# A change to a kernel

A Trainium2 kernel in raw Bass. Each change is traced through the code before it is run; then its result is given, and at the end why.

## The inputs

From the reference program:

~~~python
D_MODEL = 1024
BATCH = 1
SEQ = 2048
DEPTH = 2
BLOCK = 128
MLA_HEADS = 6
MLA_Q_RANK = 192
MLA_KV_RANK = 128
MLA_NOPE = 64
MLA_ROPE = 32
MLA_V = 64
DIFF_HEADS = 4
DIFF_QK = 32
DIFF_V = 64
SWA_HEADS = 6
SWA_KV_HEADS = 2
SWA_DIM = 64
WINDOW = 128
W_MLA = MLA_HEADS * MLA_V
W_DIFF = DIFF_HEADS * DIFF_V
W_SWA = SWA_HEADS * SWA_DIM
D_MIX = W_MLA + W_DIFF + W_SWA
IN_SIZES = (MLA_Q_RANK, MLA_KV_RANK, MLA_ROPE,
            DIFF_HEADS * 2 * DIFF_QK, DIFF_HEADS * 2 * DIFF_QK, W_DIFF,
            W_SWA, SWA_KV_HEADS * SWA_DIM, SWA_KV_HEADS * SWA_DIM,
            D_MIX)
D_IN = sum(IN_SIZES)
REL_BUCKETS = 32
REL_MAX_DIST = 128
BIAS_HEADS = DIFF_HEADS + SWA_HEADS
ROPE_THETA = 10000.0
DEEPNORM_ALPHA = (2 * DEPTH) ** 0.25
DEEPNORM_BETA = (8 * DEPTH) ** -0.25
kernel_name = "hymba_style_mla_diff_swa_encoder"
_drawn_inputs = setup_inputs
def setup_inputs(seed: int = 0) -> dict:
    key = jax.random.key(seed)
    ks = jax.random.split(key, 14)
    f32 = jnp.float32
    nrm = lambda k, shape, sc: jax.random.normal(k, shape, f32) * sc
    return {
        "x": nrm(ks[0], (BATCH, SEQ, D_MODEL), 1.0),
        "w_in": nrm(ks[1], (DEPTH, D_MODEL, D_IN), D_MODEL ** -0.5),
        "mla_q_norm": 1.0 + nrm(ks[2], (DEPTH, MLA_Q_RANK), 0.02),
        "mla_kv_norm": 1.0 + nrm(ks[3], (DEPTH, MLA_KV_RANK), 0.02),
        "mla_w_uq": nrm(ks[4], (DEPTH, MLA_Q_RANK, MLA_HEADS * (MLA_NOPE + MLA_ROPE)), MLA_Q_RANK ** -0.5),
        "mla_w_ukv": nrm(ks[5], (DEPTH, MLA_KV_RANK, MLA_HEADS * (MLA_NOPE + MLA_V)), MLA_KV_RANK ** -0.5),
        "diff_lambda": nrm(ks[6], (DEPTH, 4, DIFF_QK), 0.1),
        "diff_subln": 1.0 + nrm(ks[7], (DEPTH, DIFF_V), 0.02),
        "swa_sink": nrm(ks[8], (DEPTH, SWA_HEADS), 0.5),
        "rel_bias": nrm(ks[9], (REL_BUCKETS, BIAS_HEADS), 0.3),
        "w_out": nrm(ks[10], (DEPTH, D_MIX, D_MODEL), DEEPNORM_BETA * D_MIX ** -0.5),
        "ln_g": 1.0 + nrm(ks[11], (DEPTH, D_MODEL), 0.02),
        "ln_b": nrm(ks[12], (DEPTH, D_MODEL), 0.02),
    }
def setup_inputs(seed=0):
    import zlib
    import numpy as np
    out = dict(_drawn_inputs(seed))
    spreads = {}
    factors = {'mla_q_norm': 8.0,
     'mla_kv_norm': 8.0,
     'mla_w_uq': 3.834,
     'mla_w_ukv': 3.647,
     'diff_lambda': 8.0,
     'diff_subln': 8.0,
     'swa_sink': 64.0,
     'rel_bias': 4.791}
    for name, (base, spread) in spreads.items():
        noise = np.random.default_rng([zlib.crc32(name.encode()), seed]).standard_normal(out[name].shape)
        drawn = base * np.exp(spread * noise) if base else spread * noise
        out[name] = __import__('jax').numpy.asarray(drawn.astype(out[name].dtype))
    for name, factor in factors.items():
        out[name] = (out[name] * factor).astype(out[name].dtype)
    return out
~~~

## The kernel

This version passes the check below. Parts that the changes do not touch are left out, as marked.

~~~python
import math
from contextlib import ExitStack
import numpy as np
import concourse.bass as bass
from concourse import mybir
ALU = mybir.AluOpType
ACT = mybir.ActivationFunctionType
F32 = mybir.dt.float32
F32R = mybir.dt.float32r
AX = mybir.AxisListType
ds = bass.ds
DEPTH = 2
SEQ = 2048
D = 1024
P = 128
KD = D // P
NB = SEQ // P
CH = 512
NCH = SEQ // CH
MLA_HEADS, Q_RANK, KV_RANK, NOPE, ROPE, DV = 6, 192, 128, 64, 32, 64
DIFF_HEADS, DIFF_QK = 4, 32
SWA_HEADS, SWA_KV, SWA_DIM, WINDOW = 6, 2, 64, 128
GRP = SWA_HEADS // SWA_KV
D_MIX = (MLA_HEADS + DIFF_HEADS + SWA_HEADS) * DV
REL_BUCKETS, REL_MAX_DIST = 32, 128
# ... lines 26 to 39 left out
O_ROWS, SUMS = 4, 4
def lam_init(layer):
    return 0.8 - 0.6 * math.exp(-0.3 * layer)
def build(nc, x, w_in, w_lat, w_val, q_norm, kv_norm, w_uq, w_uk, w_uv, lam_vecs, subln, sink, rel_bias,
# ... lines 44 to 60 left out
    with ExitStack() as top:
        ident = top.enter_context(nc.sbuf_tensor("ident", [P, P], F32))
        ident_r = top.enter_context(nc.sbuf_tensor("ident_r", [P, P], F32R))
        ones = top.enter_context(nc.sbuf_tensor("ones", [P, P], F32))
        psum = top.enter_context(nc.psum_tensor("psum", [P, 8, 512], F32))
# ... lines 66 to 87 left out
    def sem(n):
        used.append(nc.alloc_semaphore(f"{name}_{n}"))
        return used[-1]
# ... lines 91 to 97 left out
def carried(shared, layer, ahead):
    nc = shared[0]
    sb = lambda n, shape, dt=F32: ahead.enter_context(nc.sbuf_tensor(f"carry{layer}_{n}", shape, dt))
    GROUP = 3 * P
# ... lines 102 to 160 left out
def input_projection(shared, layer, carry, c_ident, x, w_in, w_lat, w_val, q_norm, kv_norm, w_uq, w_uk, w_uv, c_rope, c_rope_tok,
                     raw_d, split_d, mq_d, mk_d, kr_d, v_d):
    nc, top, ident, ident_r, ones, psum = shared
    ctx, sb, sem, two = stage(shared, f"in{layer}")
    GROUP = 3 * P
    HALF, HB = SEQ // 2, NB // 2
# ... lines 167 to 169 left out
    QW, KW = MLA_HEADS * (NOPE + 2 * ROPE), MLA_HEADS * DV
    WSLOTS, SLOTS = 2, 3
    XT, LAT, VAL, CT, USE = 0, 2, 3, 4, 5
# ... lines 173 to 202 left out
    slot_of, stored_before, totals_ = {}, {}, [0] * SLOTS
    for n, (job, stores) in enumerate(order):
        slot_of[job], stored_before[job] = n % SLOTS, totals_[n % SLOTS]
# ... lines 206 to 220 left out
    with ctx:
# ... lines 222 to 244 left out
        GROUPS = [(wl_hi, wl_lo, w_lat, 0, 0), (wl_hi, wl_lo, w_lat, 1, 1), (wv_hi, wv_lo, w_val, 0, 2),
# ... lines 246 to 292 left out
        with nc.Block() as block:
# ... lines 294 to 468 left out
            def _(pe):
# ... lines 470 to 485 left out
                def latent(c, part):
                    pe.wait_ge(c_lo_ready, 4 * (c + 1))
                    for n in USE_PARTS[part]:
# ... lines 489 to 493 left out
                        if kind == "value":
                            for i, (p, w) in enumerate(((0, ukv_hi), (1, ukv_hi), (0, ukv_lo))):
                                last = nc.tensor.matmul(use_bank(u)[:, 0:KW], c_turned[:, p, 2, at * P:(at + 1) * P],
                                                        w[:, 1, :], start=(i == 0), stop=(i == 2))
                        else:
# ... lines 499 to 504 left out
                            for i, (w, p, (wb, cb, rows)) in enumerate(terms):
                                last = nc.tensor.matmul(use_bank(u), w[0:rows, wb, col:col + P], c_turned[0:rows, p, cb, :],
                                                        start=(i == 0), stop=(i == len(terms) - 1))
                        last.then_inc(use_psum, 1)
                def tile(g):
                    t, s = g % N_TILES, g % WSLOTS
                    pe.wait_ge(w_lo_ready, g + 1)
                    old = g - ring(g)
# ... lines 513 to 521 left out
                    for ch in range(2):
                        for k in range(KD):
                            for n, (w, xt) in enumerate(((w_hi, x_hi), (w_hi, x_lo), (w_lo, x_hi))):
                                last = nc.tensor.matmul(psum[:, tile_slot(g) + ch, :], w[:, s, k, :],
# ... lines 526 to 547 left out
                for hf in range(2):
                    for b in range(hf * HB, (hf + 1) * HB):
# ... lines 550 to 579 left out
                        for a in range(3):
                            last = nc.tensor.transpose(psum[:, CT, a * P:(a + 1) * P], c_tok[:, b % 2, a * P:(a + 1) * P],
# ... lines 582 to 598 left out
            def _(act):
# ... lines 600 to 605 left out
                def latent(c, part):
                    def high(kind, n):
# ... lines 608 to 610 left out
                        if kind == "turn":
# ... lines 612 to 614 left out
                            src = rot_a[rows, :]
                        else:
                            u = c * NU + use_at[kind, n]
                            act.wait_ge(use_psum, u + 1)
                            src = use_bank(u)
# ... lines 620 to 641 left out
                def group(n):
                    hi, lo, src, part, piece = GROUPS[n]
# ... lines 644 to 709 left out
            def _(dve):
# ... lines 711 to 715 left out
                def latent(c):
# ... lines 717 to 735 left out
                    first, second = slice(0, 2 * ROPE), slice(2 * ROPE, P)
# ... lines 737 to 740 left out
                def group(n):
                    hi, lo, src, part, piece = GROUPS[n]
# ... lines 743 to 835 left out
def latent_attention(shared, layer, tables, carry, lam_vecs, split_d, band_d, side_d, block_d,
                     mq_d, mk_d, kr_d, v_d, o_d):
    nc, top, ident, ident_r, ones, psum = shared
    ctx, sb, sem, two = stage(shared, f"mla{layer}")
    K, H = NOPE + ROPE, MLA_HEADS
    HALF = SEQ // 2
    UNITS, STEPS = 2 * H, 2 * H * NB
    QB = HALF // P
    LEAD, LAG, RING = 4, 2, 6
    S0, A0, PV, AUX = 0, 4, 6, 7
    Z_AT, M_AT, T_AT = 5, NB - LEAD + 1, 8
    DRAIN = Z_AT + 1
    LAST, PIECES = UNITS - 1, 8
    carry, carry_sems = carry
    o_out, q_rest, k_rest, row_max, neg_max, m_rows = (
        carry[n] for n in ("o_out", "q_rest", "k_rest", "row_max", "neg_max", "m_rows"))
    o_stored = [carry_sems[f"o_stored{b}"] for b in range(2)]
    swept, maxed, negated, m_turned, m_copied = (
        carry_sems[n] for n in ("swept", "maxed", "negated", "m_turned", "m_copied"))
    with ctx:
        q_a, k_a, q_b, k_b = ([carry[n], sb(n, [P, SEQ], F32R)] for n in ("q_a", "k_a", "q_b", "k_b"))
        v_op = sb("v_op", [P, 2, NB, DV])
        probs = sb("probs", [P, RING, HALF])
        sum_pool = sb("sum_pool", [P, 2, HALF])
        o_raw = sb("o_raw", [P, 2, CH])
        v_loaded = two("v_loaded")
        a_loaded, s_loaded, m_loaded = ([carry_sems[n], sem(f"{n}1")] for n in ("a_loaded", "s_loaded", "m_loaded"))
        scored, exped, pool_added, pv_done, pv_copied, z_psum, o_ready = (
            sem(n) for n in ("scored", "exped", "pool_added", "pv_done", "pv_copied", "z_psum", "o_ready"))
        inverted, dve_added = sem("inverted"), sem("dve_added")
# ... lines 866 to 894 left out
        with nc.Block() as block:
            @block.sync
            def _(sp):
# ... lines 898 to 905 left out
                def store(u):
                    h, c = u // 2, u % 2
                    sp.wait_ge(o_ready, PIECES * (u + 1))
                    dst = o_d[h * DV:(h + 1) * DV, c * HALF:(c + 1) * HALF].rearrange("d (a n) -> a d n", n=CH)
# ... lines 910 to 957 left out
            def _(pe):
# ... lines 959 to 989 left out
                def rest(s):
# ... lines 991 to 997 left out
                    for a in range(2):
                        rows = slice(a * NOPE, a * NOPE + ROPE + 1)
                        last = nc.tensor.matmul(psum[:, S0 + 2 * (s % 2) + a, :], k_rest[rows, kb * P:(kb + 1) * P],
                                                q_rest[rows, h % 2, c, :], start=False, stop=True)
                    last.then_inc(scored, 1)
                def product(s):
                    u, kb = s // NB, s % NB
                    b = u // 2 % 2
                    if kb == 0:
                        pe.wait_ge(v_loaded[b], 16 * (u // 4 + 1))
                        if u >= 1:
                            pe.wait_ge(pv_copied, u)
                    pe.wait_ge(exped, s + 1)
                    for a in range(2):
                        last = nc.tensor.matmul(psum[a * DV:(a + 1) * DV, PV, :], v_op[:, b, kb, :],
                                                probs[:, s % RING, a * CH:(a + 1) * CH],
                                                start=(kb == 0), stop=(kb == NB - 1))
                    last.then_inc(pv_done, 1)
                def total(u):
# ... lines 1017 to 1019 left out
                    if u >= 1:
                        pe.wait_ge(o_ready, PIECES * u)
                    if u + 1 < UNITS:
                        pe.wait_ge(m_copied, u + 2)
                    for a in range(2):
                        last = nc.tensor.matmul(psum[a * DV:(a + 1) * DV, AUX, :], ones[:, 0:DV],
                                                sum_pool[:, u % 2, a * CH:(a + 1) * CH], start=True, stop=True)
                    last.then_inc(z_psum, 1)
                for s in range(STEPS + DRAIN):
                    u, kb = s // NB, s % NB
                    if s < STEPS:
                        scores(s)
                        if tables and s == T_AT:
                            pe.wait_ge(t_loaded, 16 * 9)
                            pe.wait_ge(m_copied, 1)
                            nc.tensor.matmul(psum[0:BIAS_HEADS, AUX, 0:REL_W], table[:, :], onehot[:, :], start=True,
                                             stop=True).then_inc(rel_psum, 1)
                        if kb == M_AT and u + 1 < UNITS:
# ... lines 1038 to 1050 left out
            def _(act):
                def shift(u):
                    act.wait_ge(m_turned, u + 1)
                    nc.scalar.activation(m_rows[:, u % 2, :], psum[0:QB, AUX, 0:P], ACT.Copy).then_inc(m_copied, 1)
# ... lines 1055 to 1061 left out
                def raw_out(u):
                    act.wait_ge(pv_done, NB * (u + 1))
                    if u >= 2:
                        act.wait_ge(o_ready, PIECES * (u - 1))
                    nc.scalar.activation(o_raw[:, u % 2, :], psum[:, PV, :], ACT.Copy).then_inc(pv_copied, 1)
                for s in range(STEPS + LAG + 1):
# ... lines 1068 to 1070 left out
                    if s < STEPS:
                        act.wait_ge(scored, s + 1)
                        if s >= RING:
                            old = s - RING
                            act.wait_ge(pv_done, old + 1)
                            act.wait_ge(pool_added, added_with(old))
                            if old // NB == LAST:
                                act.wait_ge(dve_added, max(old % NB, 1))
                        nc.scalar.activation(probs[:, s % RING, :].rearrange("p (a n) -> p a n", n=CH),
                                             psum[:, S0 + 2 * (s % 2):S0 + 2 * (s % 2) + 2, :], ACT.Exp, scale=MLA_SCALE
                                             ).then_inc(exped, 1)
                    if kb == M_AT and u + 1 < UNITS:
                        shift(u + 1)
                    if tables and s == T_AT:
                        act.wait_ge(rel_psum, 1)
                        nc.scalar.activation(by_rel[:, :], psum[0:BIAS_HEADS, AUX, 0:REL_W], ACT.Copy, scale=scales[:, 0:1]
                                             ).then_inc(rel_ready, 1)
                    if tables and NB <= s < NB + 4 * DIFF_HEADS + 4 and s % 2 == 0:
                        n = (s - NB) // 2
                        h, at = n // 2, n % 2 * HALF
                        src, dst = (side_b[:, h, :], side_d[h]) if h < DIFF_HEADS else (blocks[:, :], block_d)
# ... lines 1092 to 1094 left out
                        nc.scalar.activation(side[:, n % 2, :].rearrange("p (b n) -> p b n", n=P),
                                             src[:, n % 2 * QB:(n % 2 + 1) * QB].unsqueeze(2).broadcast_to([32, QB, P]),
                                             ACT.Copy).then_inc(side_ready, 1)
                        act.wait_ge(side_ready, n + 1)
                        act.dma_start(dst[:, at:at + HALF], side[:, n % 2, :].bitcast(F32)).then_inc(side_stored[n % 2], 16)
            @block.gpsimd
            def _(pool):
                done = 0
                for u in range(UNITS):
                    mine = slice(0, CH if u == LAST else HALF)
                    acc = sum_pool[:, u % 2, mine]
                    if u >= 2:
                        pool.wait_ge(z_psum, u - 1)
                    for n, kb in enumerate(range(1, NB)):
                        s = u * NB + kb
                        pool.wait_ge(exped, s + 1)
                        start = probs[:, u * NB % RING, mine] if n == 0 else acc
                        if n:
                            pool.wait_ge(pool_added, done)
                        nc.gpsimd.tensor_tensor(acc, start, probs[:, s % RING, mine], ALU.add).then_inc(pool_added, 1)
                        done += 1
                        if tables and u == 2 and n % 2 == 0 and n // 2 < SWA_HEADS:
                            h = DIFF_HEADS + n // 2
                            pool.wait_ge(toeplitz, 16 * BIAS_HEADS)
                            nc.gpsimd.tensor_tensor(tiles[:, h, :], tiles[:, h, :], window[:, :], ALU.add
# ... lines 1120 to 1126 left out
            def _(dve):
# ... lines 1128 to 1138 left out
                def divide(u, piece):
                    at = slice(piece * CH // PIECES, (piece + 1) * CH // PIECES)
                    if piece == 0:
                        dve.wait_ge(z_psum, u + 1)
                        dve.wait_ge(pv_copied, u + 1)
                        if u >= 2:
                            dve.wait_ge(o_stored[u % 2], 32 * (u // 2))
                    nc.vector.reciprocal(psum[:, AUX, at], psum[:, AUX, at]).then_inc(inverted, 1)
# ... lines 1147 to 1152 stand in the diff
                    dve.wait_ge(exped, s + 1)
                    start = acc
                    if kb == 1:
                        dve.wait_ge(z_psum, LAST - 1)
                        start = probs[:, LAST * NB % RING, CH:HALF]
                    else:
                        dve.wait_ge(dve_added, kb - 1)
                    nc.vector.tensor_tensor(acc, start, probs[:, s % RING, CH:HALF], ALU.add).then_inc(dve_added, 1)
                for s in range(STEPS + DRAIN + 2):
                    u, kb = s // NB, s % NB
                    if s < STEPS and kb == M_AT and u + 1 < UNITS:
                        negate(u + 1)
                    if s + NB + LEAD < STEPS:
                        for g in range(2):
                            maximum(2 * (s + NB + LEAD) + g)
# ... lines 1168 to 1175 stand in the diff
                            nc.vector.tensor_scalar(far_acc[:, h, :], sides[:, 0, :], far[:, 0, h:h + 1], None, ALU.mult
                                                    ).then_inc(chain, 1)
                            dve.wait_ge(chain, 2 * h + 1)
                            nc.vector.scalar_tensor_tensor(far_acc[:, h, :], sides[:, 1, :], far[:, 1, h:h + 1],
                                                           far_acc[:, h, :], ALU.mult, ALU.add).then_inc(chain, 1)
# ... lines 1181 to 1183 left out
                        nc.vector.tensor_scalar(far_acc[:, :, :], far_acc[:, :, :], rows[:, 0:1], None, ALU.mult
                                                ).then_inc(chain, 1)
                        dve.wait_ge(chain, 2 * DIFF_HEADS + 2)
                        nc.vector.scalar_tensor_tensor(side_b[:, :, :], far_hi[:, :, :], rows[:, 1:2], far_acc[:, :, :],
                                                       ALU.mult, ALU.add).then_inc(by_block, 1)
# ... lines 1189 to 1191 left out
                    if u == LAST and kb:
                        add_last(kb)
def diff_attention(shared, layer, carry, split_d, v_d, band_d, side_d, block_d, o_d, totals):
    nc, top, ident, ident_r, ones, psum = shared
    ctx, sb, sem, two = stage(shared, f"diff{layer}")
    H = DIFF_HEADS
# ... lines 1198 to 1206 stand in the diff
    with ctx:
        q_op = [carry["q_op"], carry["q_odd"]]
        k_op = [carry["k_op"], carry["k_odd"]]
        v_op = [carry["v_op"], sb("v_op", [P, NB, DV])]
        probs = sb("probs", [P, DEEP, SEQ])
        probs1 = sb("probs1", [P, DEEP1, SEQ])
        turned = sb("turned", [P, 2, NB, 2 * P])
        o_head = sb("o_head", [DV, 2, SEQ])
# ... lines 1215 to 1220 left out
        row_sum = sb("row_sum", [P, 2, 2, 2])
        inv1 = sb("inv1", [P, 2])
        ratio = sb("ratio", [P, 2])
        loaded, v_loaded = [carry_sems["loaded"], sem("loaded1")], [carry_sems["v_loaded"], sem("v_loaded1")]
        o_stored = two("o_stored")
# ... lines 1226 to 1235 stand in the diff
            def _(sp):
                def load(h):
                    b = h % 2
                    load_diff_head(sp, h, q_op[b], k_op[b], v_op[b], band[b], loaded[b], v_loaded[b], split_d, v_d,
                                   band_d, side_d, block_d)
                def store(h):
                    b, row = h % 2, (MLA_HEADS + h) * DV
                    sp.wait_ge(o_ready, (h + 1) * (NB // 2))
                    sp.dma_start(o_d[row:row + DV, :], o_head[:, b, :]).then_inc(o_stored[b], 16)
                load(1)
                for h in range(H):
# ... lines 1247 to 1249 left out
                    if h == H - 2:
                        for part in range(2):
                            rows = slice((T_SK - T_DQ) * P, (T_SK - T_DQ) * P + SWA_KV * SWA_DIM)
                            src = split_d[part, rows, :].rearrange("(g d) n -> d g n", d=SWA_DIM)
                            if part == 0:
                                for r in range(2):
                                    sp.dma_start(carry["keys"][r * SWA_DIM:(r + 1) * SWA_DIM].bitcast(F32), src
                                                 ).then_inc(carry_sems["keys_loaded"], 16)
                            else:
                                sp.dma_start(carry["keys_lo"][0:SWA_DIM].bitcast(F32), src
# ... lines 1260 to 1264 left out
                for b in range(2):
                    sp.wait_ge(carry_sems[f"o_stored{b}"], 16 * 2 * MLA_HEADS)
                    sp.wait_ge(o_stored[b], 16 * H // 2)
            def band_pieces(qb):
                lo_, hi_ = max(qb - 1, 0) * P, min(qb + 2, NB) * P
                cuts = [lo_] + [c for c in range(CH, SEQ, CH) if lo_ < c < hi_] + [hi_]
                return [(a, z, a - (qb - 1) * P) for a, z in zip(cuts, cuts[1:])]
            @block.tensor
            def _(pe):
                def scores(n, m, half):
                    h, qb = n // NB, n % NB
                    b, at = h % 2, slice(qb * P, (qb + 1) * P)
                    if qb == 0 and m == 0 and half == 0:
# ... lines 1278 to 1285 stand in the diff
                        mine = [p for p in pieces if p[0] // CH == 2 * half + c]
                        last = nc.tensor.matmul(dst[:, c, :], q_op[b][:, m, at],
                                                k_op[b][:, m, (2 * half + c) * CH:(2 * half + c + 1) * CH],
                                                start=True, stop=not mine)
                    for part in range(2):
                        for a, z, off in pieces:
                            c = a // CH - 2 * half
                            last = nc.tensor.matmul(dst[:, c, a % CH:a % CH + z - a], ident_r[:, :],
                                                    band[b][:, part, off:off + z - a], start=False, stop=(part == 1))
                    last.then_inc(scored, 1)
# ... lines 1296 to 1307 stand in the diff
                    g = (n - 4) // 2
                    if not 0 <= g < GROUPS:
                        return
# ... lines 1311 to 1317 stand in the diff
                                                turned[:, g % 2, kb, :], start=(kb < 2), stop=(kb >= NB - 2))
                    if chunk == 3:
                        last.then_inc(pv_done, 1)
                for n in range(UNITS + DRAIN + 2):
                    on = n < UNITS
                    if on:
# ... lines 1324 to 1329 left out
                    if on:
                        scores(n, 1, 0)
                    turns(n - LAG, 1)
                    if on:
                        scores(n, 1, 1)
                    products(n, 1)
# ... lines 1336 to 1342 stand in the diff
                    act.wait_ge(shifted, 2 * n + m + 1)
                    if m == 0 and n >= DEEP:
                        act.wait_ge(turn_done, 4 * (n - DEEP + 1))
                    if m == 1 and n >= DEEP1:
                        act.wait_ge(mixed, 2 * (n - DEEP1 + 1))
                    dst = probs[:, n % DEEP, :] if m == 0 else probs1[:, n % DEEP1, :]
                    if m == 0 and n >= 2:
                        act.wait_ge(summed, n - 1)
                    for half in range(2):
                        nc.scalar.activation(dst[:, half * HALF:(half + 1) * HALF].rearrange("p (a n) -> p a n", n=CH),
                                             banks(n, m, half), ACT.Exp, bias=shift[:, n % 2, m:m + 1], scale=DIFF_SCALE,
# ... lines 1354 to 1360 stand in the diff
                        return
                    act.wait_ge(turn_done, 4 * n + c + 1)
# ... lines 1363 to 1369 stand in the diff
                    act.wait_ge(pv_done, g + 1)
                    if g >= 2:
                        act.wait_ge(o_ready, g - 1)
                    nc.scalar.activation(odd[:, g % 2, :], psum[DV:P, PV, 0:2 * P], ACT.Copy).then_inc(odd_out, 1)
                act.wait_ge(dots_ready, 1)
                nc.scalar.activation(dots[:, 2:4], dots[:, 0:2], ACT.Exp).then_inc(dots_exp, 1)
                for n in range(UNITS + DRAIN + 2):
                    on = n < UNITS
# ... lines 1378 to 1381 left out
                    if 1 <= n <= UNITS:
                        scale(n - 1)
                    if n % 2:
                        odd_half((n - 5) // 2)
                    if on:
                        exp(n, 1)
            @block.gpsimd
# ... lines 1389 to 1408 stand in the diff
                def maximum(n, m, half):
                    dve.wait_ge(scored, 4 * n + 2 * m + half + 1)
                    nc.vector.tensor_reduce(row_max[:, n % 2, m, half:half + 1], banks(n, m, half), AX.XY, ALU.max
                                            ).then_inc(maxed, 1)
                def to_shift(n, m):
                    dve.wait_ge(maxed, 4 * n + 2 * m + 2)
                    if n >= 2:
                        dve.wait_ge(exped, 4 * (n - 2) + 2 * m + 2)
                    nc.vector.tensor_scalar(shift[:, n % 2, m:m + 1], row_max[:, n % 2, m, 0:1],
                                            row_max[:, n % 2, m, 1:2], -DIFF_SCALE, ALU.max, ALU.mult
                                            ).then_inc(shifted, 1)
                def ratios(n):
                    if not 0 <= n < UNITS:
                        return
                    h, qb = n // NB, n % NB
                    dve.wait_ge(exped, 4 * (n + 1))
                    nc.vector.tensor_reduce(totals[:, :, qb, h], row_sum[:, n % 2, :, :], AX.X, ALU.add
                                            ).then_inc(summed, 1)
                    dve.wait_ge(summed, n + 1)
                    nc.vector.reciprocal(inv1[:, n % 2:n % 2 + 1], totals[:, 1, qb, h:h + 1]).then_inc(inverted, 1)
                    dve.wait_ge(inverted, n + 1)
                    if n >= 2:
                        dve.wait_ge(times_ratio, 2 * (n - 1))
                    nc.vector.tensor_scalar(ratio[:, n % 2:n % 2 + 1], inv1[:, n % 2:n % 2 + 1],
                                            totals[:, 0, qb, h:h + 1], dots[:, 0:1], ALU.mult, ALU.mult
                                            ).then_inc(ratio_ready, 1)
                def copy(n, c):
                    if not 0 <= n < UNITS:
                        return
                    dve.wait_ge(turn_done, 4 * n + c + 1)
# ... lines 1439 to 1445 stand in the diff
                    h, at = g // (NB // 2), g % (NB // 2) * 2 * P
                    dve.wait_ge(odd_out, g + 1)
                    if at == 0 and h >= 2:
                        dve.wait_ge(o_stored[h % 2], 16 * (h // 2))
                    nc.vector.tensor_tensor(o_head[:, h % 2, at:at + 2 * P], psum[0:DV, PV, 0:2 * P],
                                            odd[:, g % 2, :], ALU.add).then_inc(o_ready, 1)
                dve.wait_ge(lam_loaded, 16)
                for a in range(2):
                    nc.vector.tensor_tensor(prod[:, a, :], vecs[:, 2 * a, :], vecs[:, 2 * a + 1, :], ALU.mult
                                            ).then_inc(lam_chain, 1)
                dve.wait_ge(lam_chain, 2)
                nc.vector.tensor_reduce(dots[:, 0:2], prod[:, :, :], AX.X, ALU.add).then_inc(dots_ready, 1)
# ... lines 1458 to 1460 left out
                nc.vector.tensor_scalar(dots[:, 0:1], dots[:, 1:2], -lam_init(layer), None, ALU.add
                                        ).then_inc(lam_chain, 1)
                dve.wait_ge(lam_chain, 4)
                for n in range(UNITS + DRAIN + 2):
                    on = n < UNITS
# ... lines 1466 to 1468 left out
                        maximum(n, 0, 1)
                        to_shift(n, 0)
                    copy(n - LAG, 0)
                    ratios(n - 1)
                    if on:
# ... lines 1474 to 1479 stand in the diff
    nc = shared[0]
    CO = 2 * P
    NT = DIFF_HEADS * DV // P
    sb = lambda n, shape, dt=F32: ahead.enter_context(nc.sbuf_tensor(f"early{layer}_{n}", shape, dt))
    early = {n: carry[0][n] for n in ("queries", "keys", "keys_lo", "w_hi", "w_lo", "z_hi", "o_in")}
# ... lines 1485 to 1492 left out
    names = ["w_loaded", "g_loaded", "o_loaded", "consts"] + [f"o_stored{b}" for b in range(O_ROWS)]
# ... lines 1494 to 1499 left out
def window_attention(shared, layer, early, sink, split_d, v_d, band_f_d, raw_d, w_out, subln, c_pairs, o_d):
    nc, top, ident, ident_r, ones, psum = shared
    ctx, sb, sem, two = stage(shared, f"win{layer}")
# ... lines 1503 to 1505 left out
    H = SWA_HEADS
    DEEP, ROWS = 3, O_ROWS
    CO = 2 * P
# ... lines 1509 to 1513 left out
    o_stored = [shared_sems[f"o_stored{b}"] for b in range(ROWS)]
    with ctx:
# ... lines 1516 to 1519 left out
        probs = sb("probs", [P, DEEP, H, 3 * P])
# ... lines 1521 to 1527 left out
        q_loaded = [shared_sems["q_loaded"]] + [sem(f"q_loaded{c}") for c in range(1, NCH)]
        v_loaded = [sem(f"v_loaded{c}") for c in range(NCH)]
        consts, negated, scored, topped, exped, gapped, sink_exped = (
            sem(n) for n in ("consts", "negated", "scored", "topped", "exped", "gapped", "sink_exped"))
        denoms, inverted, scaled, turn_done, pv_done, o_ready = (
            sem(n) for n in ("denoms", "inverted", "scaled", "turn_done", "pv_done", "o_ready"))
        copied = [sem(f"{n}_copied") for n in ("act", "dve")]
        w_cast, w_cut, part_gated, part_hi, sq_ready = (
            sem(n) for n in ("w_cast", "w_cut", "part_gated", "part_hi", "sq_ready"))
# ... lines 1537 to 1549 left out
        with nc.Block() as block:
            @block.sync
            def _(sp):
# ... lines 1553 to 1555 left out
                for c in range(NCH):
# ... lines 1557 to 1561 left out
                    if c:
                        for part in range(2):
                            src = split_d[part, SQ0:SQ0 + H * SWA_DIM, at].rearrange("(h d) n -> d h n", d=SWA_DIM)
                            sp.dma_start(queries[part * SWA_DIM:(part + 1) * SWA_DIM, c - 1].bitcast(F32), src
# ... lines 1566 to 1572 left out
                for qb in range(NB):
                    sp.wait_ge(o_ready, qb + 1)
                    at = slice(qb * P, (qb + 1) * P)
                    for g in range(SWA_KV):
                        row = O0 + g * GRP * DV
                        sp.dma_start(o_d[row:row + GRP * DV, at].rearrange("(h d) n -> d h n", d=DV),
                                     o_rows[g * DV:(g + 1) * DV, qb % ROWS]).then_inc(o_stored[qb % ROWS], 16)
                    if qb == 3:
                        for b in range(2):
                            sp.wait_ge(o_stored[b], 16 * SWA_KV)
                        sp.dma_start(o_in[:, :, :], o_d[:, 0:CO].rearrange("(k p) n -> p k n", p=P)).then_inc(o_loaded, 16)
            @block.gpsimd
            def _(pool):
                for qb in range(NB):
                    pool.wait_ge(inverted, qb + 1)
                    for h in range(H):
                        w = width(qb) * P
                        row = probs[:, qb % DEEP, h, 0:w]
                        nc.gpsimd.tensor_tensor(row, row, inv[:, qb % 2, h:h + 1].broadcast_to([P, w]), ALU.mult
                                                ).then_inc(scaled, 1)
            @block.tensor
            def _(pe):
                def scores(qb, h):
# ... lines 1596 to 1600 left out
                    if u >= RING:
                        pe.wait_ge(exped, u - RING + 1)
                    dst = psum[:, u % RING, 0:w]
                    nc.tensor.matmul(dst, q_op(h, qb), k_op[:, h // GRP, keys], start=True, stop=False)
                    nc.tensor.matmul(dst, q_op(h, qb), k_lo[:, h // GRP, keys], start=False, stop=True
                                     ).then_inc(scored, 1)
                def turns(qb, i):
# ... lines 1608 to 1610 left out
                    if n >= 2:
                        pe.wait_ge(copied[n % 2], n // 2)
                    for r in range(GRP):
                        last = nc.tensor.transpose(psum[:, TURN0 + n % 2, r * P:(r + 1) * P],
                                                   probs[:, qb % DEEP, g * GRP + r, k * P:(k + 1) * P], ident[:, :])
                    last.then_inc(turn_done, 1)
                def pv(qb):
# ... lines 1618 to 1624 left out
                    for k in range(a, z):
                        for g in range(SWA_KV):
                            last = nc.tensor.matmul(psum[g * DV:(g + 1) * DV, PV, 0:GRP * P], v_op[:, g, k, :],
# ... lines 1628 to 1649 left out
            def _(act):
# ... lines 1651 to 1661 left out
                def copy(qb, i):
                    n, dst, src = copy_args(qb, i)
# ... lines 1664 to 1696 left out
            def _(dve):
# ... lines 1698 to 1717 left out
                def copy(qb, i):
                    n, dst, src = copy_args(qb, i)
# ... lines 1720 to 1763 left out
def output_projection(shared, layer, early, x, raw_d, o_d, totals, ln_g, ln_b, dst):
    nc, top, ident, ident_r, ones, psum = shared
    ctx, sb, sem, two = stage(shared, f"out{layer}")
    CO = 2 * P
# ... lines 1768 to 1771 left out
    MS, RT = 6, 7
    early, shared_sems = early
    w_hi, w_lo, z_hi, pairs, gain = (early[n] for n in ("w_hi", "w_lo", "z_hi", "pairs", "gain"))
    o_stored = [shared_sems[f"o_stored{b}"] for b in range(O_ROWS)]
    with ctx:
# ... lines 1777 to 1801 left out
        with nc.Block() as block:
# ... lines 1803 to 1840 left out
            def _(pe):
                def squares(c):
# ... lines 1843 to 1845 left out
                    for t in range(TB):
                        for j in range(NT):
                            at = (t * NT + j) * 2
                            last = nc.tensor.matmul(psum[:, MS, at:at + 2], sq[c % 2][:, j, t * P:(t + 1) * P],
                                                    pairs[:, DV - 1:DV + 1], start=True, stop=True)
                    last.then_inc(sq_psum, 1)
                def turn(c):
# ... lines 1853 to 1855 left out
                    for t in range(TB):
                        for j in range(NT):
                            at = (t * NT + j) * 2
                            last = nc.tensor.transpose(psum[:, RT, j * CO + t * P:j * CO + (t + 1) * P],
# ... lines 1860 to 1862 left out
                def project(n):
# ... lines 1864 to 1871 left out
                    for i, k in enumerate(ORDER):
# ... lines 1873 to 1876 left out
                        for m, (zt, w) in enumerate(((z_hi[:, c % 2], w_hi), (z_hi[:, c % 2], w_lo), (z_lo[:, c % 2], w_hi))):
                            for f in range(D // CH):
                                last = nc.tensor.matmul(psum[:, 2 * (n % 3) + f, :], zt[:, k, at],
# ... lines 1880 to 2020 left out
def t5_buckets():
    rel = np.arange(-(2 * P - 1), 2 * P)
    half = REL_BUCKETS // 2
# ... lines 2024 to 2102 left out
~~~

## The check

Each version is built for the chip and then run in the instruction-level simulator with its race detector on. The run must end, and the outputs must be finite and agree with the reference within bounds. A version can fail by a data race, a semaphore race, a deadlock, NaN or inf, wrong values, a read of memory that it has not written, or a refusal by the build. The simulator fills memory that was never written with NaN and refuses most reads of bytes that still belong to an earlier tile.

## Change 1, to the kernel above

~~~diff
--- before.py
+++ after.py
@@ -1147,6 +1147,14 @@
                     dve.wait_ge(inverted, PIECES * u + piece + 1)
                     nc.vector.tensor_tensor(o_out[:, u % 2, at], o_raw[:, u % 2, at], psum[:, AUX, at], ALU.mult
                                             ).then_inc(o_ready, 1)
+                def divide_last():
+                    dve.wait_ge(z_psum, UNITS)
+                    dve.wait_ge(pv_copied, UNITS)
+                    dve.wait_ge(o_stored[LAST % 2], 32 * (LAST // 2))
+                    nc.vector.reciprocal(psum[:, AUX, :], psum[:, AUX, :]).then_inc(inverted, 1)
+                    dve.wait_ge(inverted, PIECES * LAST + 1)
+                    nc.vector.tensor_tensor(o_out[:, LAST % 2, :], o_raw[:, LAST % 2, :], psum[:, AUX, :], ALU.mult
+                                            ).then_inc(o_ready, PIECES)
                 def add_last(kb):
                     acc = sum_pool[:, LAST % 2, CH:HALF]
                     s = LAST * NB + kb
@@ -1168,8 +1176,11 @@
                             if Z_AT < kb <= Z_AT + PIECES // 2 and u >= 1:
                                 divide(u - 1, 2 * (kb - Z_AT - 1) + g)
                     elif kb == Z_AT + 1:
-                        for n in range(PIECES):
-                            divide(u - 1, n)
+                        if u == UNITS:
+                            divide_last()
+                        else:
+                            for n in range(PIECES):
+                                divide(u - 1, n)
                     if tables and s == T_AT + 1:
                         dve.wait_ge(t_loaded, 16 * 9)
                         for h in range(DIFF_HEADS):
@@ -1198,9 +1209,11 @@
     UNITS, GROUPS = H * NB, H * NB // 2
     HALF = SEQ // 2
     SLOTS, TURN, PV = 3, 6, 7
+    FILL = 2 * (SLOTS + 1)
     DEEP, DEEP1 = 4, 3
     LAG = 2
     DRAIN = 4
+    LATE = UNITS - 2
     LOADS = 16 * 14
     carry, carry_sems = carry
     vecs, lam_loaded = carry["vecs"], carry_sems["lam_loaded"]
@@ -1226,10 +1239,17 @@
         lam_chain, dots_ready, dots_exp = (sem(n) for n in ("lam_chain", "dots_ready", "dots_exp"))
         scored, maxed, shifted, exped, summed, inverted, ratio_ready = (
             sem(n) for n in ("scored", "maxed", "shifted", "exped", "summed", "inverted", "ratio_ready"))
-        act_scaled, times_ratio, mixed, turn_done, copied, pv_done, odd_out, o_ready = (
-            sem(n) for n in ("act_scaled", "times_ratio", "mixed", "turn_done", "copied", "pv_done", "odd_out", "o_ready"))
+        act_scaled, times_ratio, mixed, turn_done, pv_done, odd_out, o_ready = (
+            sem(n) for n in ("act_scaled", "times_ratio", "mixed", "turn_done", "pv_done", "odd_out", "o_ready"))
+        dve_copied, act_copied, dve_mixed = sem("dve_copied"), sem("act_copied"), sem("dve_mixed")
+        def copies(n, c):
+            return (act_copied if c % 2 else dve_copied), 2 * n + c // 2 + 1
+        def turn_bank(n, c):
+            return 0 if n >= LATE and c % 2 else TURN
+        def slot_of(i):
+            return i % (SLOTS + 1) if i < FILL else (i - FILL) % SLOTS
         def banks(n, m, half):
-            slot = (4 * n + 2 * m + half) % SLOTS
+            slot = slot_of(4 * n + 2 * m + half)
             return psum[:, 2 * slot:2 * slot + 2, :]
         with nc.Block() as block:
             @block.sync
@@ -1278,8 +1298,9 @@
                         pe.wait_ge(loaded[b], LOADS * (h // 2 + 1))
                         pe.wait_ge(v_loaded[b], 32 * (h // 2 + 1))
                     i = 4 * n + 2 * m + half
-                    if i >= SLOTS:
-                        pe.wait_ge(exped, i - SLOTS + 1)
+                    old = max((j for j in range(i) if slot_of(j) == slot_of(i)), default=-1)
+                    if old >= 0:
+                        pe.wait_ge(exped, old + 1)
                     dst = banks(n, m, half)
                     pieces = [p for p in band_pieces(qb) if p[0] // CH // 2 == half]
                     for c in range(2):
@@ -1296,12 +1317,24 @@
                 def turns(n, c):
                     if not 0 <= n < UNITS:
                         return
-                    pe.wait_ge(mixed, 2 * n + c // 2 + 1)
-                    if n or c:
-                        pe.wait_ge(copied, 4 * n + c)
+                    if n < LATE:
+                        pe.wait_ge(mixed, 2 * n + c // 2 + 1)
+                    elif c < 2:
+                        pe.wait_ge(dve_mixed, n - LATE + 1)
+                    else:
+                        pe.wait_ge(mixed, 2 * LATE + n - LATE + 1)
+                    if n < LATE or (n, c) == (LATE, 0):
+                        if n or c:
+                            pe.wait_ge(*copies(n - (c == 0), (c - 1) % 4))
+                        else:
+                            pe.wait_ge(exped, FILL)
+                    elif (n, c) == (LATE, 1):
+                        pe.wait_ge(exped, 4 * UNITS)
+                    else:
+                        pe.wait_ge(*copies(n - (c < 2), (c - 2) % 4))
                     for k in range(4):
                         kb = 4 * c + k
-                        last = nc.tensor.transpose(psum[:, TURN, k * P:(k + 1) * P],
+                        last = nc.tensor.transpose(psum[:, turn_bank(n, c), k * P:(k + 1) * P],
                                                    probs[:, n % DEEP, kb * P:(kb + 1) * P], ident[:, :])
                     last.then_inc(turn_done, 1)
                 def products(n, place):
@@ -1311,7 +1344,7 @@
                     b, chunk = g // (NB // 2) % 2, 2 * ((n - 4) % 2) + place
                     if chunk == 0 and g >= 1:
                         pe.wait_ge(o_ready, g)
-                    pe.wait_ge(copied, 4 * (2 * g + 1) + chunk + 1)
+                    pe.wait_ge(*copies(2 * g + 1, chunk))
                     for kb in range(4 * chunk, 4 * chunk + 4):
                         e = kb % 2
                         last = nc.tensor.matmul(psum[e * DV:(e + 1) * DV, PV, 0:2 * P], v_op[b][:, kb, :],
@@ -1336,7 +1369,7 @@
                     turns(n - LAG, 2)
             def copy_args(n, c):
                 dst = turned[:, n // 2 % 2, 4 * c:4 * c + 4, n % 2 * P:(n % 2 + 1) * P]
-                return dst, psum[:, TURN, :].rearrange("p (k n) -> p k n", n=P)
+                return dst, psum[:, turn_bank(n, c), :].rearrange("p (k n) -> p k n", n=P)
             @block.scalar
             def _(act):
                 def exp(n, m):
@@ -1354,7 +1387,8 @@
                                              accum_out=row_sum[:, n % 2, m, half:half + 1]).then_inc(exped, 1)
                 def scale(n):
                     act.wait_ge(ratio_ready, n + 1)
-                    first = probs1[:, n % DEEP1, 0:CH]
+                    at = 0 if n < LATE else HALF
+                    first = probs1[:, n % DEEP1, at:at + CH]
                     nc.scalar.activation(first, first, ACT.Copy, scale=ratio[:, n % 2:n % 2 + 1]).then_inc(act_scaled, 1)
                 def copy(n, c):
                     if not 0 <= n < UNITS:
@@ -1363,7 +1397,7 @@
                     if n >= 4:
                         act.wait_ge(pv_done, n // 2 - 1)
                     dst, src = copy_args(n, c)
-                    nc.scalar.activation(dst, src, ACT.Copy).then_inc(copied, 1)
+                    nc.scalar.activation(dst, src, ACT.Copy).then_inc(act_copied, 1)
                 def odd_half(g):
                     if not 0 <= g < GROUPS:
                         return
@@ -1389,20 +1423,25 @@
             def _(pool):
                 for n in range(UNITS):
                     pool.wait_ge(ratio_ready, n + 1)
-                    second, third = probs1[:, n % DEEP1, CH:HALF], probs1[:, n % DEEP1, HALF:SEQ]
+                    at = 0 if n < LATE else HALF
+                    done = 2 * n if n < LATE else LATE + n
+                    second = probs1[:, n % DEEP1, at + CH:at + HALF]
                     nc.gpsimd.tensor_tensor(second, second, ratio[:, n % 2:n % 2 + 1].broadcast_to([P, HALF - CH]),
                                             ALU.mult).then_inc(times_ratio, 1)
                     pool.wait_ge(act_scaled, n + 1)
-                    pool.wait_ge(times_ratio, 2 * n + 1)
-                    nc.gpsimd.tensor_tensor(probs[:, n % DEEP, 0:HALF], probs[:, n % DEEP, 0:HALF],
-                                            probs1[:, n % DEEP1, 0:HALF], ALU.add).then_inc(mixed, 1)
+                    pool.wait_ge(times_ratio, done + 1)
+                    nc.gpsimd.tensor_tensor(probs[:, n % DEEP, at:at + HALF], probs[:, n % DEEP, at:at + HALF],
+                                            probs1[:, n % DEEP1, at:at + HALF], ALU.add).then_inc(mixed, 1)
+                    if n >= LATE:
+                        continue
+                    third = probs1[:, n % DEEP1, HALF:SEQ]
                     nc.gpsimd.tensor_tensor(third, third, ratio[:, n % 2:n % 2 + 1].broadcast_to([P, HALF]), ALU.mult
                                             ).then_inc(times_ratio, 1)
-                    pool.wait_ge(times_ratio, 2 * n + 2)
+                    pool.wait_ge(times_ratio, done + 2)
                     nc.gpsimd.tensor_tensor(probs[:, n % DEEP, HALF:SEQ], probs[:, n % DEEP, HALF:SEQ], third, ALU.add
                                             ).then_inc(mixed, 1)
                 pool.wait_ge(o_ready, (H - 1) * (NB // 2))
-                pool.wait_ge(mixed, 2 * UNITS)
+                pool.wait_ge(mixed, LATE + UNITS)
                 nc.gpsimd.memset(carry["keys_lo"][SWA_DIM:P].bitcast(F32), 0.0).then_inc(carry_sems["zeroed"], 1)
             @block.vector
             def _(dve):
@@ -1439,7 +1478,14 @@
                     if n >= 4:
                         dve.wait_ge(pv_done, n // 2 - 1)
                     dst, src = copy_args(n, c)
-                    nc.vector.tensor_copy(dst, src).then_inc(copied, 1)
+                    nc.vector.tensor_copy(dst, src).then_inc(dve_copied, 1)
+                def mix(n):
+                    if not LATE <= n < UNITS:
+                        return
+                    dve.wait_ge(ratio_ready, n + 1)
+                    nc.vector.scalar_tensor_tensor(probs[:, n % DEEP, 0:HALF], probs1[:, n % DEEP1, 0:HALF],
+                                                   ratio[:, n % 2:n % 2 + 1], probs[:, n % DEEP, 0:HALF],
+                                                   ALU.mult, ALU.add).then_inc(dve_mixed, 1)
                 def output(g):
                     if not 0 <= g < GROUPS:
                         return
@@ -1474,6 +1520,7 @@
                         maximum(n, 1, 0)
                         maximum(n, 1, 1)
                         to_shift(n, 1)
+                    mix(n - 1)
                     if n % 2:
                         output((n - 5) // 2)
 def early_output(shared, layer, carry, ahead):
~~~

### Trace

1. Hunks in diff order.
- `divide_last()`: DVE, bank AUX=7, `o_out`/`o_raw` slot 1, sems `inverted`, `o_ready` (+8).
- DVE loop: calls it when `u == UNITS`.
- Constants: FILL=8, LATE=62, with UNITS=64, SLOTS=3.
- Sems: `copied` becomes `dve_copied` and `act_copied`; `dve_mixed` is new. Helpers `copies`, `turn_bank`, `slot_of`.
- `banks`: slots 0..3 for scores 0..7, so banks 6 and 7 hold scores 3 and 7.
- PE `scores`: wait on the previous user of the slot.
- PE `turns`: new waits, bank 0 for odd c from unit 62.
- PE `products`: waits `copies(2g+1, chunk)`.
- `copy_args`, ACT `scale` and `copy`, DVE `copy`: bank, half and semaphore.
- Pool: units 62 and 63 handle only columns 1024..2047; final wait 126.
- DVE `mix`: columns 0..1023 of units 62 and 63.

2. `divide_last`. The first branch ends when s+20 reaches 192, at s=172. At s=182, u=11 and kb=6, so the else arm divides unit 10 in eight pieces. At s=198, u=12 and kb=6, so `divide_last` runs; the loop reaches 199. Before it, `inverted` is 8*11=88; the reciprocal makes 89, and the wait is `PIECES * LAST + 1` = 89. `z_psum` 12, `pv_copied` 12 and `o_stored[1]` 32*5 are the values the piecewise form used for u=11. The multiply has one PSUM input and one SBUF input, both 512 columns, one bank. Legal.

3. `o_ready` goes 88 to 96 in one step. Waiters: `store(11)` wants 96, PE `total(11)` wants 88, ACT `raw_out(11)` and PE `turn_max(11)` want 80. No waiter needs a middle value. The Trainium skill overview lists compute semaphores as stepping by 1; could an increment of 8 on a Vector instruction be refused? The printed lines contain no other compute increment above 1. This is the one point that the lines do not settle; the same call form takes a count for DMAs, and the arithmetic is right if it is accepted.

4. First score slots. i=0..3 use slots 0..3 with no earlier user. i=4..7 wait for `exped` 1..4. i=8 is `(8-8)%3`=0, old=4, wait 5. i=9: slot 1, old 5, wait 6. i=10: slot 2, old 6, wait 7. i=11: slot 0, old 8, wait 9. i=255: 247%3=1, old 252, wait 253, the old distance of 3. The exp waits `shifted`, which follows both `maximum` reads, so the wait also covers the DVE reads.

5. Who next touches banks 6 and 7? `turns(0,0)` waits `exped` 8, so scores 3 and 7 have been maximised and exponentiated. `products` for g=0 writes bank 7 later in PE order, after `copies(1,0)`, itself after that wait. Does PE block something it needs? `turns(0,0)` is in PE iteration 2. `exp(1,1)` needs scores of iteration 1 and `shifted` 4; `scale(0)` needs `ratio_ready` 1, which needs `exped` 4. Nothing needs a turn. No cycle.

6. Does the previous stage still use bank 7? Latent attention's last DVE reads of AUX precede its block's end. Score 3 has no semaphore toward them. The block boundary code (`stage`) is left out; diff-stage tensors such as `probs` are allocated only after `with ctx` of the previous stage has been left, with ACT writing `probs` without waiting for earlier readers on other engines. That arrangement needs the block's end to join the engines, and the same join covers bank 7.

7. Split copy counters. The printed DVE loop has `copy(n - LAG, 0)`; other copy calls are left out. `copies` takes even c as DVE, odd as ACT. With two per unit, in order, value 2n+c//2+1 fits: copies(0,0)=1, copies(0,2)=2, copies(1,0)=3. Each counter has one incrementing engine whose queue is FIFO, so a value names one prefix.
- `turns(0,1)` waits copies(0,0)=dve 1; `turns(1,0)` waits copies(0,3)=act 2; both name the previous user of bank 6.
- `products` g=5 chunk 2 reads both column halves of `turned`, written by units 10 and 11. copies(11,2)= dve 24, and copy (10,2) is dve 22 from the same engine. Covered.

8. Late turns.
- (62,0): bank 6, waits copies(61,3).
- (62,1): bank 0, waits `exped` 256, all scores consumed.
- (62,2): bank 6, copies(62,0). (62,3): bank 0, copies(62,1).
- (63,0): copies(62,2). (63,1): copies(62,3). (63,2): copies(63,0). (63,3): copies(63,1).
Each covers the last reader of its own bank. Scores stop at iteration 63 and turns of 62 begin at 64, so bank 0 gets no score write afterwards. Simultaneous reads by ACT are in bank 0, by DVE in bank 6, so no collision there.

9. Pool counts. n=61: done 122, waits 123, 124; `mixed` ends at 124. n=62: done=124, one `times_ratio` to 125, wait 125; `mixed` 125. n=63: done=125, wait 126; `mixed` 126. `turns` for c>=2 waits 2*62+0+1=125 and 126. The final Pool wait is LATE+UNITS=126. `ratios(63)` waits `times_ratio` 124, which is the second multiply of unit 61, issued after Pool saw `act_scaled` 62; so both readers of slot 1 of `ratio` are done. `exp(63,1)` waits `mixed` 122, unit 60 complete; no later unit reuses the `probs1` of 62 or 63, so no exp must wait on `mix`.

10. Halves. For n>=62 ACT scales 1024..1535, Pool scales 1536..2047 and adds 1024..2047. DVE `mix` uses 0..1023 of `probs1`, unscaled, with multiply by `ratio` and add to `probs`. Every column is scaled once. The byte ranges are disjoint from ACT's and Pool's. Its inputs come after `exped` 4(n+1), waited in `ratios(n)` on DVE, and `ratio_ready` n+1 fences the same-engine scalar read. Both tensors start at partition 0, so neither the different-quadrant hang nor a partition rule applies. `turns` c<2 waits `dve_mixed` 1 and 2, for mix(62) and mix(63).

11. Could the tail lock? mix(62) comes in DVE iteration 63 after `to_shift(63,1)`, so exp(63,1) is not behind it. PE iteration 64 needs `dve_mixed` 1 and `exped` 256; both come from iterations 63. mix(63) ends DVE iteration 64, which before it needs copy(62,0), served by PE iteration 64. turns(63,0) is in PE iteration 65. `output(29)` follows mix(62) and needs products of PE iteration 63, whose copies belong to unit 59. No cycle in the printed calls; the hidden calls keep (n,c) order, since the old `copied` count of 4n+c required it.

12. Weighing. No race, stale read or cycle was found. The riskiest new access is score 3/7 in banks 6 and 7, closed by `pe.wait_ge(exped, FILL)`; second is bank 0 for late turns, closed by `pe.wait_ge(exped, 4 * UNITS)`. The remaining doubt is the increment of 8 on one Vector instruction, and the unseen copy calls. The version is expected to pass.

Verdict before the run: it passes the check (chance of passing: 85 in 100).

### Result

The version passed the check. It also gave the right result on a Trainium2 chip.

## Why change 1 passed

A near version failed with a data race:

~~~text
PsumBankConflict: PSUM bank conflict (core 0): PE WRITE(psum) and the earlier DVE READ(psum) both use PSUM bank 6, partitions 0-31, and nothing orders them: the earlier instruction is DVE instruction #1533 and engine PE is only synchronized with DVE instructions through #1532.
Prior Instruction I-17073 : DVE TensorCopy wait:S[diff0_pv_done]>=30 out=[dt.float32@diff0_turned_set+6144:[[8192, 128], [256, 4], [1, 128]]] in=[dt.float32@psum_set+3072:[[4096, 128], [1, 512]]]  update:S[diff0_dve_copied]++1
[cut]
~~~

From that version to this one:

~~~diff
--- before.py
+++ after.py
@@ -1324,5 +1324,5 @@
                     else:
                         pe.wait_ge(mixed, 2 * LATE + n - LATE + 1)
-                    if n < LATE or c == 0:
+                    if n < LATE or (n, c) == (LATE, 0):
                         if n or c:
                             pe.wait_ge(*copies(n - (c == 0), (c - 1) % 4))
~~~

The easiest place to break is the change of bank rotation in `turns`. From unit 62, `turn_bank` alternates banks 6 and 0, so from turn (62,2) on the previous user of a turn's bank lies two turns back. Turn (63,0) writes bank 6, last read by DVE `copy(62,2)`. In the passing version `(n, c) == (LATE, 0)` is false there, so `pe.wait_ge(*copies(n - (c < 2), (c - 2) % 4))` waits for `dve_copied` 126.

The near version had `n < LATE or c == 0`. Turn (63,0) then took `copies(62, 3)`, which is `act_copied` 126: ACT's read of bank 0. Nothing ordered DVE's read of bank 6. The message identifies the read exactly: `diff0_pv_done` >= 30 and `diff0_turned_set+6144` give 4096 (set 31 % 2) + 2048 (c=2) + 0 (even unit), hence `copy(62,2)`, and `psum_set+3072` is bank 6. It does not name the PE write, but the changed condition gives a different wait for turn (63,0) alone, and the next write to bank 6, turn (63,2), waits for `dve_copied` 127; so the write is turn (63,0).

The deciding rule is the checker's, in the message: two engines on one PSUM bank need an order. The Trainium skill's page on PSUM also says the hardware does not arbitrate such an access and raises `PSUM_COLLISION`. The near version on a chip: not run.

The trace in hindsight. The forecast was right. Step 8 decided it: its table lists "(63,0): copies(62,2)", the wait that the near version lacked, and covers the last reader of each bank for all eight late turns. Step 12 ranks two other waits as riskiest; the near version keeps both, so its run tests neither. The pass, with the right result on a chip, settles step 3's doubt: `.then_inc(o_ready, PIECES)` on a Vector instruction is accepted and works. Step 6 rested on the left-out `stage` code, and steps 7 and 11 on left-out `copy` calls; these remain unseen.

To carry over. When part of a loop starts alternating between two PSUM banks and the copies out are counted per engine, list for each turn, at the switch and at the first turn of every later unit, the last reader of that same bank, and check that the wait covers that reader.
